# A change to a kernel

A Trainium2 kernel in raw Bass. Each change is traced through the code before it is run; then its result is given, and at the end why.

## The inputs

From the reference program:

~~~python
D_MODEL = 1024
BATCH = 1
SEQ = 2048
DEPTH = 1
MEM_LEN = 256
SB_HEADS = 4
SB_HEAD_DIM = 128
SB_WIDTH = SB_HEADS * SB_HEAD_DIM
Q_BLOCK = 128
POOL_WINDOWS = (2, 4, 8, 16)
POOL_GROUPS = 4
POOL_GROUP_DIM = 128
POOL_WIDTH = POOL_GROUPS * POOL_GROUP_DIM
LRU_BLOCKS = 8
LRU_BLOCK_DIM = 64
LRU_WIDTH = LRU_BLOCKS * LRU_BLOCK_DIM
CONV_WIDTH = 4
LRU_C = 8.0
XA_HEADS = 4
XA_HEAD_DIM = 128
XA_WIDTH = XA_HEADS * XA_HEAD_DIM
N_BRANCH = 4
BRANCH_WIDTH = 512
DN_ALPHA = (2 * DEPTH) ** 0.25
DN_BETA = (8 * DEPTH) ** -0.25
LN_EPS = 1e-5
SPLIT_SIZES = (SB_WIDTH, SB_WIDTH, SB_WIDTH, SB_WIDTH, POOL_WIDTH, POOL_WIDTH, LRU_WIDTH, LRU_WIDTH, XA_WIDTH, XA_WIDTH, N_BRANCH * D_MODEL)
IN_WIDTH = 10 * 512 + N_BRANCH * D_MODEL
kernel_name = 'hybrid_stickbreak_pool_rglru_memxattn'
_drawn_inputs = setup_inputs
def setup_inputs(seed: int = 0) -> dict:
    key = jax.random.key(seed)
    ks = jax.random.split(key, 20)
    f32 = jnp.float32
    nrm = lambda k, shape, fan_in, mult=1.0: jax.random.normal(k, shape, f32) * (fan_in ** -0.5) * mult
    x = jax.random.normal(ks[0], (BATCH, SEQ, D_MODEL), f32)
    mem = jax.random.normal(ks[1], (BATCH, MEM_LEN, D_MODEL), f32)
    w_in = nrm(ks[2], (DEPTH, D_MODEL, IN_WIDTH), D_MODEL)
    w_pool = nrm(ks[3], (DEPTH, POOL_GROUPS, POOL_GROUP_DIM, POOL_GROUP_DIM), POOL_GROUP_DIM)
    pool_scale = 1.0 + 0.02 * jax.random.normal(ks[4], (DEPTH, POOL_WIDTH), f32)
    conv_w = nrm(ks[5], (DEPTH, CONV_WIDTH, LRU_WIDTH), CONV_WIDTH)
    conv_b = 0.01 * jax.random.normal(ks[6], (DEPTH, LRU_WIDTH), f32)
    w_rg = nrm(ks[7], (DEPTH, LRU_BLOCKS, LRU_BLOCK_DIM, LRU_BLOCK_DIM), LRU_BLOCK_DIM)
    b_rg = 0.01 * jax.random.normal(ks[8], (DEPTH, LRU_WIDTH), f32)
    w_ig = nrm(ks[9], (DEPTH, LRU_BLOCKS, LRU_BLOCK_DIM, LRU_BLOCK_DIM), LRU_BLOCK_DIM)
    b_ig = 0.01 * jax.random.normal(ks[10], (DEPTH, LRU_WIDTH), f32)
    a_c = jax.random.uniform(ks[11], (DEPTH, LRU_WIDTH), f32, minval=0.9, maxval=0.999)
    sig = a_c ** (1.0 / LRU_C)
    lru_L = jnp.log(sig) - jnp.log1p(-sig)
    w_mem_kv = nrm(ks[12], (DEPTH, D_MODEL, 2 * XA_WIDTH), D_MODEL)
    w_branch = nrm(ks[13], (DEPTH, N_BRANCH, BRANCH_WIDTH, D_MODEL), BRANCH_WIDTH, DN_BETA)
    w_out = nrm(ks[14], (DEPTH, D_MODEL, D_MODEL), D_MODEL, DN_BETA)
    ln_g = 1.0 + 0.02 * jax.random.normal(ks[15], (DEPTH, D_MODEL), f32)
    ln_b = 0.02 * jax.random.normal(ks[16], (DEPTH, D_MODEL), f32)
    return {'x': x, 'mem': mem, 'w_in': w_in, 'w_pool': w_pool, 'pool_scale': pool_scale,
            'conv_w': conv_w, 'conv_b': conv_b, 'w_rg': w_rg, 'b_rg': b_rg, 'w_ig': w_ig, 'b_ig': b_ig,
            'lru_L': lru_L, 'w_mem_kv': w_mem_kv, 'w_branch': w_branch, 'w_out': w_out,
            'ln_g': ln_g, 'ln_b': ln_b}
def setup_inputs(seed=0):
    import zlib
    import numpy as np
    out = dict(_drawn_inputs(seed))
    spreads = {}
    factors = {'mem': 6.048,
     'pool_scale': 200.0,
     'conv_b': 200.0,
     'b_rg': 200.0,
     'b_ig': 200.0,
     'w_mem_kv': 5.701,
     'ln_g': 23.431,
     'ln_b': 23.421,
     'conv_w': 25.984,
     'w_rg': 64.0,
     'w_ig': 37.592,
     'lru_L': 44.536}
    for name, (base, spread) in spreads.items():
        noise = np.random.default_rng([zlib.crc32(name.encode()), seed]).standard_normal(out[name].shape)
        drawn = base * np.exp(spread * noise) if base else spread * noise
        out[name] = __import__('jax').numpy.asarray(drawn.astype(out[name].dtype))
    for name, factor in factors.items():
        out[name] = (out[name] * factor).astype(out[name].dtype)
    return out
~~~

## The kernel

This version passes the check below. Parts that the changes do not touch are left out, as marked.

~~~python
from contextlib import ExitStack
import concourse.bass as bass
from concourse import mybir
F32 = mybir.dt.float32
F32R = mybir.dt.float32r
ALU = mybir.AluOpType
ACT = mybir.ActivationFunctionType
AX_X = mybir.AxisListType.X
P = 128
SEQ = 2048
D = 1024
MEM = 256
HALVES = 2
T = SEQ // HALVES
C = 512
# ... lines 16 to 44 left out
WO0 = MEM_TILES + 2 * PAIRS
PIECES = 14
PRODUCTS = 7
B11, T1, B21, T2, B22, T3, T4 = range(0, 14, 2)
NU = 14
PLAIN = {B11: (0, 0), B11 + 1: (2, 0), B21: (4, 0), B21 + 1: (6, 0), B22: (4, 1), B22 + 1: (6, 1)}
PLACE = (0, 1, 2, 3, 8, 9, 4, 5, 6, 7, 10, 11, 12, 13)
SUM_ORDER = ((T1, T1 + 1, T3, T2, T4, T3 + 1, T2 + 1, T4 + 1), (T3, T3 + 1, T1, T1 + 1, T2, T2 + 1, T4, T4 + 1))
HI_ORDER = ((0, 1, 2, 3, 4, 10, 6, 5, 11, 7, 8, 9, 12, 13), (4, 5, 0, 1, 10, 11, 2, 3, 6, 7, 8, 9, 12, 13))
LO_ORDER = ((0, 1, 2, 3, 4, 6, 5, 7, 10, 8, 9, 11, 12, 13), (4, 5, 0, 1, 2, 3, 6, 7, 8, 9, 10, 11, 12, 13))
BLOCKS = C // P
HALF = C // 2
KEPT = 4
LAST, QUARTER = 896, D // 4
TURN, TAIL = 3, 5
LEAD = ((4, 4, 4, 4), (4, 2, 2, 2))
AHEAD, BESIDE = 6, 3
PROMPT = (4, 5, 8, 9)
def wait_if(engine, semaphore, count):
    if count > 0:
        engine.wait_ge(semaphore, count)
def steps_of(half):
    out = []
    for c in range(NC):
        own = half * NC + c
        for k in range(own, -1, -1):
            for j in range(BLOCKS):
                out.append((c, k, j, C - P * (j + 1) if k == own else 0, k == own, k == 0))
    return out
STEPS = [steps_of(h) for h in range(HALVES)]
NS = [len(s) for s in STEPS]
ENDS = [[max(i for i, step in enumerate(s) if step[0] == c) for c in range(NC)] for s in STEPS]
ND = NC * BLOCKS
def first_step(half, h):
    return half * HEADS * NS[0] + h * NS[half]
def first_group(half, h):
    return first_step(half, h) // BLOCKS
def diagonals(half, h, s):
    return (half * HEADS + h) * ND + sum(step[4] for step in STEPS[half][:s + 1])
def filling(half, h):
    g0 = half * PAIRS
    if h + 1 < HEADS:
        return [(g, i) for g in (g0 + 2 * h + 2, g0 + 2 * h + 3) for i in range(PIECES)]
    return [(g0 + M0, i) for i in range(PIECES)] + [(g0 + M0 + 1, i) for i in range(AHEAD)]
def beside(half, h):
    return [(g, i) for g, i in filling(half, h) if g % PAIRS != M0 + 1 or i < BESIDE]
def with_values(s):
    return s >= TAIL + 2 and s % BLOCKS in (0, BLOCKS - 1)
def share_of(half, h, s):
    if half and h + 1 == HEADS and 0 < s < 5:
        return 8
    return 1 + (s % BLOCKS == 0) if with_values(s) else 6 if half and s >= NS[half] else 4 if half else 2
def halves_filled(half, h, s):
    n = 2 * len(filling(half, h))
    whole = sum(share_of(half, h, t) for t in range(NS[half] + TAIL))
    part = sum(share_of(half, h, t) for t in range(min(s + 1, NS[half] + TAIL)))
    made = 2 * LEAD[half][h] + (n - 2 * LEAD[half][h]) * part // whole
    return made if half else made // 2 * 2
def filled(half, h, s):
    return halves_filled(half, h, s) // 2
def stage_of(g):
    l = g % PAIRS
    for name, first, n in (("head", 0, 0), ("merge", M0, 0), ("pool", POOL0, 1), ("merge", M1, 1), ("lru", LRU0, 2),
                           ("merge", M2, 2), ("xa", XA0, 3), ("merge", M3, 3)):
        if l >= first:
            found = name, n, l - first
    return found
def build(nc, xt, xrow, memt, w8, w4, wgate, wpool, prm, cst, ln_g, ln_b, out):
    with ExitStack() as ctx:
        base = (nc.sbuf_base + 31) // 32 * 32
        KIB = 1024
        def at(name, kib, shape, dt=F32):
            return nc.alloc_sbuf_tensor_at(name, [P] + shape, dt, offset=base + int(kib * KIB))
        def sem(name):
            return ctx.enter_context(nc.semaphore(name))
        XBH = [at(f"XBH{b}", 8 * PLACE[b], [2, C], F32R) for b in range(NU)]
        XBL = [at(f"XBL{b}", 8 * PLACE[b] + 4, [2, C], F32R) for b in range(NU)]
        XBS = {b: at(f"XBS{b}", 8 * PLACE[b] + 4, [2, C]) for b in range(NU) if b not in PLAIN}
        RAW = [at(f"RAW{p}", 112 + 4 * p, [KD, P]) for p in range(2)]
        WH1, WHS, WH2 = at("WH1", 120, [KD, P], F32R), at("WHS", 124, [2 * KD, P], F32R), at("WH2", 132, [4, P], F32R)
# ... lines 125 to 134 stand in the diff
        IDENT = at("IDENT", RC + 1, [P])
        NEVER = at("NEVER", RC + 1.5, [P])
        COUNT = at("COUNT", RC + 2, [len(WINDOWS), HALO])
        PRM = at("PRM", RC + 2.25, [KB, P_ALL])
        HSTATE = at("HSTATE", RC + 2.40625, [KB])
        LHALO = at("LHALO", RC + 2.46875, [KB, 4])
        PHALO = at("PHALO", RC + 2.53125, [KB, HALO])
        SM = at("SM", RC + 2.78125, [32])
        SM2 = at("SM2", RC + 2.90625, [64])
        STATS = at("STATS", RC + 3.15625, [TB, 12])
        ST = [at(f"ST{i}", R + 4 * i, [T]) for i in range(3)]
        STL = [at(f"STL{i}", R + 4 * i, [T], F32R) for i in range(3)]
        KHT = [at(f"KHT{i}", R + 12 + 4 * i, [T], F32R) for i in range(2)]
        QH = at("QH", R + 20, [T], F32R)
        QL = at("QL", R + 24, [T], F32R)
        QR = at("QR", R + 24, [T])
        SHARE = [at(f"SHARE{i}", R + 28 + 2 * i, [C]) for i in range(2)]
# ... lines 152 to 160 stand in the diff
        PS = [at(f"PS{i}", R + 32 + 4.0625 * i, [HALO + T]) for i in range(2)]
        PLH = at("PLH", R + 40.125, [T], F32R)
        PLL = at("PLL", R + 44.125, [T], F32R)
        PU = at("PU", R + 48.25, [HALO + T])
        PG = [at(f"PG{i}", R + 52.3125 + 4 * i, [T]) for i in range(2)]
        WPR = at("WPR", R, [HEADS, P])
# ... lines 167 to 178 stand in the diff
        PTH = [at(f"PTH{c}", R + k, [MEM // P, C], F32R) for c, k in enumerate((44, 60.25))]
        PTL = [at(f"PTL{c}", R + k, [MEM // P, C], F32R) for c, k in enumerate((0, 64.25))]
        XQL = at("XQL", R + 48, [T], F32R)
        XQR = at("XQR", R + 48, [T])
        AG = [at(f"AG{i}", R + 52 + 4 * i, [T]) for i in range(2)]
        PB = [at(f"PB{c}", R + 4 + 4 * c, [C // P * MEM]) for c in range(NC)]
        PB_LAST = [at(f"PBL{c}", R + k, [C // P * MEM]) for c, k in enumerate((32, 52))]
        KM = [at(f"KM{i}", R + 68.25 + i, [MEM], F32R) for i in range(2)]
        VM = [at(f"VM{i}", R + k, [MEM // P, P], F32R) for i, k in enumerate((70.25, 28))]
        WO = [[at(f"WO{i}H", 32 * i, [KD, C], F32R), at(f"WO{i}L", 32 * i + 16, [KD, C], F32R)] for i in range(2)]
        MERGED = at("MERGED", 64, [FT, T])
        MH = [at(f"MH{i}", 96 + 4 * i, [KD, P], F32R) for i in range(2)]
        ML = [at(f"ML{i}", 104 + 4 * i, [KD, P], F32R) for i in range(2)]
        LNG = at("LNG", R + 28, [D])
        LNB = at("LNB", R + 16, [D])
        RES = [at(f"RES{i}", R + k, [D]) for i, k in enumerate((20, 64.25, 24))]
        OR = [at(f"OR{i}", k, [KD, P]) for i, k in enumerate((112, 116, 120, 134, 124, 138, 128, 142))]
        XBE = {b: at(f"XBE{b}", R + k, [2, C]) for b, k in ((T3, 0), (T3 + 1, 12), (T1, 4), (T1 + 1, 8))}
        XRAW = [at(f"XRAW{j}", R + 32 + 8 * j, [2, T]) for j in range(KD // 2)]
        CRAW = at("CRAW", 96, [C_ALL])
        MW = at("MW", 32, [MEM_TILES, KD, P])
        MRAW = at("MRAW", R + 8, [KD, MEM])
        KMA = [at(f"KMA{i}", R + 24 + 4 * i, [HEADS, MEM], F32R) for i in range(2)]
        VMA = [at(f"VMA{i}", R + k, [HEADS, MEM // P, P], F32R) for i, k in enumerate((16, 64.25))]
        pk_q = nc.dram_tensor("pk_q", (HALVES, HEADS, P, T), F32).ap()
        pk_k = nc.dram_tensor("pk_k", (HEADS, P, SEQ // C, 2, C), F32).ap()
        pk_v = nc.dram_tensor("pk_v", (HEADS, P, SEQ // P, 2, P), F32).ap()
        pk_y = nc.dram_tensor("pk_y", (2, P, T), F32).ap()
        pk_t = nc.dram_tensor("pk_t", (NC, P, C // P * MEM), F32).ap()
        pk_m = nc.dram_tensor("pk_m", (FT, P, T), F32).ap()
        km_keep = nc.dram_tensor("km_keep", (2, P, HEADS * MEM), F32).ap()
        vm_keep = nc.dram_tensor("vm_keep", (2, P, HEADS * MEM), F32).ap()
        def bank(name, n=1):
            return ctx.enter_context(nc.psum_tensor(name, [P, n * C], F32))
        J = [bank(f"J{i}") for i in range(3)]
        ZZ, JX, AO = bank("ZZ", 2), bank("JX"), bank("AO", 2)
        Z0, Z1, ACC, OB = ZZ[:, 0:C], ZZ[:, C:2 * C], AO[:, 0:C], AO[:, C:2 * C]
        ZB, TB_ = [Z0, Z1], [JX, ACC]
        BR = [[Z0, Z1], [ACC, OB]]
        KBANK = [ACC, OB, JX, J[2]]
        ROWS = J + [JX, Z0, Z1, ACC, OB]
        LAST_ROWS = [ROWS[7], ROWS[0]]
        w_raw, w_hi, s_raw = [sem(f"w_raw{i}") for i in range(2)], sem("w_hi"), sem("s_raw")
        a_lo, s_lo, t_lo = sem("a_lo"), sem("s_lo"), sem("t_lo")
        pr_done, cp_done, ad_done = sem("pr_done"), sem("cp_done"), sem("ad_done")
        x_in, t_raw, x_hi, x_lo = [sem(f"x_in{i}") for i in range(KD // 2)], sem("t_raw"), sem("x_hi"), sem("x_lo")
        big_raw = [sem(f"big_raw{k}") for k in range(FT)]
        c_in, c_made, exp_l, small = sem("c_in"), sem("c_made"), sem("exp_l"), sem("small")
        m_in, mw_first = [sem(f"m_in{i}") for i in range(4)], sem("mw_first")
        mv_first, mv_second = sem("mv_first"), sem("mv_second")
        mk_hi, mk_kept = sem("mk_hi"), sem("mk_kept")
        mk_done, mk_free, mv_done, mv_free = sem("mk_done"), sem("mk_free"), sem("mv_done"), sem("mv_free")
        q_kept, k_kept, y_kept = sem("q_kept"), sem("k_kept"), sem("y_kept")
        v_kept = [sem("v_hi_kept"), sem("v_lo_kept")]
        k_hi, k_lo, q_in, q_hi, q_lo = sem("k_hi"), sem("k_lo"), sem("q_in"), sem("q_hi"), sem("q_lo")
        k_in, v_in = [sem(f"k_in{i}") for i in range(2)], sem("v_in")
        y_back = sem("y_back")
        v_tr, v_hi, v_blk = sem("v_tr"), sem("v_hi"), sem("v_blk")
        z_done, z_masked, share_done = sem("z_done"), sem("z_masked"), sem("share_done")
        scan_done, w_done, ones_made = sem("scan_done"), sem("w_done"), sem("ones_made")
        wt_done, wt_hi, wt_lo, pv_done = sem("wt_done"), sem("wt_hi"), sem("wt_lo"), sem("pv_done")
        sig, sil, y_f, y_hi, y_lo = sem("sig"), sem("sil"), sem("y_f"), sem("y_hi"), sem("y_lo")
        b_raw, b_hi, b_lo = [sem(f"b_raw{i}") for i in range(2)], sem("b_hi"), sem("b_lo")
        branch_done, gate_sig, mu_done, merged = sem("branch_done"), sem("gate_sig"), sem("mu_done"), sem("merged")
        m_kept, mb_in, m_back = [sem(f"m_kept{i}") for i in range(2)], [sem(f"mb_in{i}") for i in range(2)], sem("m_back")
        pw_in, pw_hi, pw_lo = sem("pw_in"), sem("pw_hi"), sem("pw_lo")
        pl_f, pl_hi, pl_lo, mix_done = sem("pl_f"), sem("pl_hi"), sem("pl_lo"), sem("mix_done")
        gw_in, xc_act, xc_f = sem("gw_in"), sem("xc_act"), sem("xc_f")
        gates_done, l_sig, l_act = sem("gates_done"), sem("l_sig"), sem("l_act")
        r_in, i_in, l_in = sem("r_in"), sem("i_in"), sem("l_in")
        l_var, l_root, l_scan = sem("l_var"), sem("l_root"), sem("l_scan")
        km_back, vm_back, xq_hi, xq_lo = sem("km_back"), sem("vm_back"), sem("xq_hi"), sem("xq_lo")
        sc_done, pt_hi, mx_done, ex_done = sem("sc_done"), sem("pt_hi"), sem("mx_done"), sem("ex_done")
        nm_done, pt_done, xo_done = sem("nm_done"), sem("pt_done"), sem("xo_done")
        pb_made, pb_kept, pt_in = sem("pb_made"), [sem(f"pb_kept{c}") for c in range(NC)], [sem(f"pt_in{c}") for c in range(NC)]
        wo_hi = sem("wo_hi")
        wo_dve, wo_pool = sem("wo_dve"), sem("wo_pool")
        mt_hi, mt_lod, mt_lop = sem("mt_hi"), sem("mt_lod"), sem("mt_lop")
        row_part, row_done, row_free, stat_done = sem("row_part"), sem("row_done"), sem("row_free"), sem("stat_done")
        xr_in, ln_in, var_done, std_done = [sem(f"xr_in{i}") for i in range(3)], sem("ln_in"), sem("var_done"), sem("std_done")
# ... lines 259 to 302 left out
        def dest(g):
# ... lines 304 to 311 left out
            if kind == "lru":
                return LU_[i % 2][:, 4:], LG[i % 2][:]
# ... lines 314 to 316 left out
        def _(sp):
# ... lines 318 to 336 left out
            def keep_keys(g):
                half, h = g // PAIRS, g % PAIRS // 2
                hh = half * HEADS + h
                for part, of in enumerate((KHT[h % 2], places(half, STL)[1])):
# ... lines 341 to 350 left out
            def load_k(half, h, i):
                n, k = first_group(half, h) + i, STEPS[half][BLOCKS * i][1]
                if i == 0:
                    sp.wait_ge(k_kept, 32 * (half * HEADS + h + 1))
                wait_if(sp, z_done, BLOCKS * (n - 1))
                sp.dma_start(KC[n % 2][:].bitcast(F32), pk_k[h, :, k ^ 1]).then_inc(k_in[n % 2], 16)
            def load_v(half, h, i):
                n, k = first_group(half, h) + i, STEPS[half][BLOCKS * i][1]
# ... lines 359 to 364 left out
                sp.dma_start(VC[:].bitcast(F32), pk_v[h, :, BLOCKS * (k ^ 1):BLOCKS * (k ^ 1) + BLOCKS]).then_inc(v_in, 16)
# ... lines 366 to 383 left out
            def attention(half, h):
# ... lines 385 to 387 left out
                for s in range(ns + TAIL + 1):
# ... lines 389 to 399 left out
                    elif BLOCKS < s <= ns and s % BLOCKS == 0:
                        load_v(half, h, s // BLOCKS - 1)
                    if BLOCKS <= s and s % BLOCKS == 0 and s + BLOCKS < ns:
                        load_k(half, h, s // BLOCKS + 1)
# ... lines 404 to 434 left out
            def order_gates(half, h):
# ... lines 436 to 445 left out
                for dst, src in ((LR[h][lower], first[lower]), (LR[h][upper], second[upper])):
# ... lines 447 to 543 left out
            for part, made in enumerate((mv_first, mv_second)):
# ... lines 545 to 569 left out
            for half in range(HALVES):
# ... lines 571 to 583 left out
                for n, first in enumerate((POOL0, LRU0, XA0)):
# ... lines 585 to 624 left out
        def _(pe):
# ... lines 626 to 712 left out
            def scores(half, h, s):
                gs = first_step(half, h) + s
                c, k, j, a, diag, end = STEPS[half][s]
                n = gs // BLOCKS
# ... lines 717 to 737 left out
            def values(half, h, i):
# ... lines 739 to 744 left out
                blocks = j + 2 if diag else BLOCKS
                for b in range(blocks):
                    q = P if diag and b == j + 1 else 0
                    mm = pass3(OB[:, j * P + q:j * P + HALF], (VC[:, BLOCKS - 1 - b, 0, :], VC[:, BLOCKS - 1 - b, 1, :]),
                               (WTH[:, gp % 2, b, q:HALF], WTL[:, gp % 2, b, q:HALF]), diag and j == 0 and b == 0)
                mm.then_inc(pv_done, 1)
            def attention(half, h):
# ... lines 752 to 754 left out
                for s in range(ns + TAIL + 1):
                    if s < ns:
                        scores(half, h, s)
                    first = with_values(s) and s < ns + TAIL and s % BLOCKS != 0
                    if first:
                        values(half, h, 2 * ((s - TAIL - 2) // BLOCKS))
                    for k in range(halves_filled(half, h, s - 1), halves_filled(half, h, s)):
                        piece(*fill[k // 2], (k % 2,))
                    if with_values(s) and s < ns + TAIL and not first:
                        values(half, h, 2 * ((s - TAIL - 2) // BLOCKS) + 1)
                    if 0 <= s - TURN < ns:
                        turned(half, h, s - TURN)
            def branch(half, n, i):
                for p in range(2):
# ... lines 769 to 771 left out
                    for k in range(KB):
                        if f == 0:
                            pe.wait_ge(y_lo, (half * NB + n) * KB + k + 1)
                        for m, (w, y) in enumerate(((BH, YH), (BH, YL), (BL, YH))):
# ... lines 776 to 904 left out
        def _(act):
# ... lines 906 to 1067 left out
            for part, made in enumerate((mw_first, big_raw[0])):
# ... lines 1069 to 1093 left out
            def shares(half, h, s):
# ... lines 1095 to 1101 left out
                nc.scalar.activation(KEEP[:, gs % 2, 1:n + 1], ZB[gs % 2][:, 0:n], ACT.Sigmoid, scale=-1.0
# ... lines 1103 to 1107 left out
            def turned_hi(half, h, s):
                gs = first_step(half, h) + s
                c, k, j, a, diag, end = STEPS[half][s]
                n = j + 1 if diag else BLOCKS
# ... lines 1112 to 1237 left out
            def gate_values(half, h):
# ... lines 1239 to 1243 left out
                for b, (dst, made) in enumerate(((Y[HEADS - 1], ZZ), (XC[(h + 1) % 2], AO))):
# ... lines 1245 to 1249 left out
            def decays(half, h):
                hh = half * HEADS + h
                last = h + 1 == HEADS
                if not last:
                    silu_of(half, 2, h, half * PAIRS + LRU0 + h, LG[h % 2][:])
                act.wait_ge(r_in, 32 * (hh + 1))
                r, nsp, once = LR[h][:], PRM[:, h, P_NSPH:P_NSPH + 1], PRM[:, h, P_NSP:P_NSP + 1]
# ... lines 1257 to 1261 left out
                nc.scalar.activation(LA[:], r, ACT.Exp, scale=nsp, bias=nsp).then_inc(l_act, 1)
                act.wait_ge(l_act, 3 * hh + 2)
                nc.scalar.activation(r, r, ACT.Exp, scale=once, bias=once).then_inc(l_act, 1)
                if last:
                    act.wait_ge(i_in, 32 * (hh + 1))
                    silu_of(half, 2, h, half * PAIRS + LRU0 + h, LG[h % 2][:])
            def root(half, h):
                table(SET_SQRT)
                act.wait_ge(l_var, half * HEADS + h + 1)
                r = LR[h][:]
# ... lines 1272 to 1385 left out
        def _(dve):
# ... lines 1387 to 1556 left out
            def remainder(half, h, s):
# ... lines 1558 to 1560 left out
                n, before = C - a, C - STEPS[half][s - BLOCKS][3]
                if h == 0 and s < 2:
                    dve.wait_ge(ones_made, half + 1)
                wait_if(dve, wt_done, gs - BLOCKS + 1)
                V_.tensor_tensor_scan(REST[:, j, 0:n + 1], KEEP[:, gs % 2, 0:n + 1], ZB[gs % 2][:, 0:1].broadcast_to([P, n + 1]),
                                      1.0 if diag else REST[:, j, before:before + 1], ALU.mult, ALU.bypass
                                      ).then_inc(scan_done, 1)
            def turned_lo(half, h, s):
                gs = first_step(half, h) + s
                c, k, j, a, diag, end = STEPS[half][s]
                n, p, q = j + 1 if diag else BLOCKS, gs // 2 % 2, slice(j % 2 * P, (j % 2 + 1) * P)
# ... lines 1572 to 1575 left out
                V_.tensor_tensor(WTL[:, p, 0:n, q], TB_[gs % 2][:, 0:n * P].rearrange("p (b q) -> p b q", q=P),
                                 WTH[:, p, 0:n, q].bitcast(F32), ALU.subtract).then_inc(wt_lo, 1)
            def output(half, h, c):
                dve.wait_ge(pv_done, 2 * (first_group(half, h) + (ENDS[half][c] + 1) // BLOCKS))
# ... lines 1580 to 1586 left out
            def attention(half, h):
                ns, fill = NS[half], beside(half, h)
                rest_queries(half, h)
                if h == 0:
                    V_.memset(KEEP[:, :, 0:1], 1.0).then_inc(ones_made, 1)
# ... lines 1592 to 1715 left out
            def variance(half, h):
                hh = half * HEADS + h
                dve.wait_ge(l_act, 3 * hh + 3)
                r = LR[h][:]
# ... lines 1720 to 1725 left out
            def recur(half, h):
# ... lines 1727 to 1729 left out
                r = LR[h][:]
                link(V_.scalar_tensor_tensor(r, r, 0.5 * ROOT_DOWN, LI[h][:], ALU.mult, ALU.mult))
                link(V_.tensor_copy(SM2[:, 0:1], HSTATE[:, h:h + 1]))
                link(V_.tensor_tensor_scan(LT[:], LA[:], r, SM2[:, 0:1], ALU.mult, ALU.add))
                V_.tensor_copy(HSTATE[:, h:h + 1], LT[:, T - 1:T]).then_inc(l_scan, 1)
                dve.wait_ge(l_scan, hh + 1)
            def recurred(half, h):
                dve.wait_ge(sil, (half * NB + 2) * KB + h + 1)
                for c in range(NC):
                    s = slice(c * C, (c + 1) * C)
                    V_.tensor_tensor(Y[h][:, s], LT[:, s], Y[h][:, s], ALU.mult).then_inc(y_f, 1)
# ... lines 1741 to 1815 left out
            for half in range(HALVES):
# ... lines 1817 to 1854 left out
                for h in range(HEADS):
                    hooks = {11: lambda: convolve(half, h)}
                    if h:
                        hooks[13] = lambda: (variance(half, h - 1), rest_of_second(g0 + LRU0 + h + 1),
                                             silu(half, 2, h - 1, LG[(h - 1) % 2][:]),
# ... lines 1860 to 1864 left out
                merge(half, 2, {1: lambda: recur(half, HEADS - 2), 5: lambda: recurred(half, HEADS - 2),
                                11: lambda: (variance(half, HEADS - 1),
                                             silu(half, 2, HEADS - 1, LG[(HEADS - 1) % 2][:])),
# ... lines 1868 to 2093 left out
def kernel(**inputs):
# ... lines 2095 to 2112 left out
    for r, name in enumerate(("w_rg", "w_ig")):
# ... lines 2114 to 2126 left out
    for g, w in enumerate(WINDOWS):
# ... lines 2128 to 2138 left out
~~~

## The check

Each version is built for the chip and then run in the instruction-level simulator with its race detector on. The run must end, and the outputs must be finite and agree with the reference within bounds. A version can fail by a data race, a semaphore race, a deadlock, NaN or inf, wrong values, a read of memory that it has not written, or a refusal by the build. The simulator fills memory that was never written with NaN and refuses most reads of bytes that still belong to an earlier tile.

## Change 1, to the kernel above

~~~diff
--- before.py
+++ after.py
@@ -125,10 +125,10 @@
         WL1, WLS, WL2 = at("WL1", 134, [KD, P], F32R), at("WLS", 138, [2 * KD, P], F32R), at("WL2", 146, [4, P], F32R)
         SR = at("SR", 138, [2 * KD, P])
         R = 148
-        RC = R + 71.25
+        RC = R + 71.3125
         Y = [at(f"Y{h}", R + k, [T]) for h, k in enumerate((20, 24, 12, 16))]
         YL = [at(f"YL{h}", R + k, [T], F32R) for h, k in enumerate((20, 24, 12, 16))]
-        B = R + 48.03125
+        B = R + 48.25
         BRAW = [at(f"BRAW{i}", B + 2 * i, [KB, P]) for i in range(2)]
         BH = [at(f"BH{i}", B + 4 + 2 * i, [KB, P], F32R) for i in range(2)]
         BL = [at(f"BL{i}", B + 8 + 2 * i, [KB, P], F32R) for i in range(2)]
@@ -152,9 +152,9 @@
         REST = at("REST", R + 32, [BLOCKS, C + 2])
         WTH = at("WTH", R + 40.03125, [2, BLOCKS, HALF], F32R)
         KC = [at(f"KC{i}", R + 48.03125 + 4 * i, [2, C], F32R) for i in range(2)]
-        KEEP = at("KEEP", R + 56.03125, [2, C + 2])
-        WTL = at("WTL", R + 60.0625, [2, BLOCKS, HALF], F32R)
-        VC = at("VC", R + 68.0625, [BLOCKS, 2, P], F32R)
+        KEEP = at("KEEP", R + 56.25, [2, C + 1])
+        WTL = at("WTL", R + 60.28125, [2, BLOCKS, HALF], F32R)
+        VC = at("VC", R + 68.28125, [BLOCKS, 2, P], F32R)
         GT = [ST[1], ST[2], ST[0], at("GT3", R + 28, [T])]
         YH = [at(f"YH{h}", R + k, [T], F32R) for h, k in enumerate((40, 32, 36, 44))]
         MB = [at(f"MB{i}", R + 60.25 + 4 * i, [T]) for i in range(2)]
@@ -167,12 +167,12 @@
         WPH = at("WPH", R + 2, [HEADS, P], F32R)
         WPL = at("WPL", R + 28, [HEADS, P], F32R)
         LI_ = [at(f"LI{i}", R + k, [T]) for i, k in enumerate((0, 4, 44.03125))]
-        LR_ = [at(f"LR{i}", R + k, [T]) for i, k in enumerate((28, 8, 52.0625))]
+        LR_ = [at(f"LR{i}", R + k, [T]) for i, k in enumerate((28, 8, 52.25))]
         LI, LR = [LI_[i] for i in (0, 1, 0, 2)], [LR_[i] for i in (0, 1, 0, 2)]
         XC = [at(f"XC{i}", R + 32 + 4 * i, [T]) for i in range(2)]
         LU_ = [at(f"LU{i}", R + k, [4 + T]) for i, k in enumerate((48.03125, 40))]
-        LG = [at(f"LG{i}", R + 52.0625 + 4 * i, [T]) for i in range(2)]
-        LA, LT = at("LA", R + 60.0625, [T]), at("LT", R + 64.0625, [T])
+        LG = [at(f"LG{i}", R + 52.25 + 4 * i, [T]) for i in range(2)]
+        LA, LT = at("LA", R + 60.25, [T]), at("LT", R + 64.25, [T])
         WGR = at("WGR", R + 68.25, [P])
         XQH = at("XQH", R + 32, [T], F32R)
         PR = [at(f"PR{c}", R + 36 + 4 * c, [C // P, MEM]) for c in range(NC)]
~~~

### Trace

1. Hunks in order, offsets in KiB past R unless said.
 - RC goes from 71.25 to 71.3125, moving IDENT through STATS by 64 bytes. B goes from 48.03125 to 48.25, moving BRAW, BH and BL.
 - KEEP goes from 56.03125 to 56.25, and its rows shrink from 514 to 513 words. WTL goes to 60.28125 and VC to 68.28125.
 - LR_[2] and LG[0] go to 52.25, LG[1] to 56.25, LA to 60.25 and LT to 64.25.
 - No semaphore, PSUM bank or loop changes.

2. KEEP's width. Does any printed access need word 513? ACT writes `KEEP[:, gs % 2, 1:n + 1]` and the scan reads `0:n + 1` with n = C - a. At j=0 of a diagonal group a=384, so n=128. At j=3 a=0, so n=512 and the slice is 0:513, exactly the row. Column 0 comes from `V_.memset(KEEP[:, :, 0:1], 1.0)`, which covers both rows under the new stride. Row 1 starts at byte 2052, a multiple of 4, so the fp32 operand is aligned. The input and output of the scan both have n+1 words. The width closes.

3. Attention layout in bytes. REST is 4*514*4 = 8224, covering 32..40.03125. WTH covers 40.03125..48.03125 and the KC pair 48.03125..56.03125. KEEP is 2*513*4 = 4104, covering 56.25..60.2578125. WTL is 8192, covering 60.28125..68.28125. VC is 4096, covering 68.28125..72.28125. IDENT is at RC+1 = 72.3125, and nothing else is allocated between RC and RC+1. With the old RC, IDENT would start at 72.25 under VC's last 32 bytes, so the RC move is needed and is enough. Every other constant is placed relative to RC and moves with it.

4. Top of memory. STATS starts at 148+71.3125+3.15625 = 222.46875 past `base`. Its first dimension TB and `nc.sbuf_base` are not printed, so the exact end cannot be formed. Growth is 64 bytes. A refusal would need a margin below that, which remains a small open risk.

5. Merge layout. BRAW covers 48.25..52.25, BH 52.25..56.25, BL 56.25..60.25. MB starts at 60.25, so BL only touches it. YH ends at 48. The three do not overlap.

6. Recurrence layout. LU_[0] is 1028 words, ending at 52.046875. LG[0] covers 52.25..56.25, LG[1] 56.25..60.25, LA 60.25..64.25, LT 64.25..68.25, and WGR starts at 68.25. LR[3] shares LG[0]'s bytes, as it did when both stood at 52.0625. For h=3 the gate is LG[1], which begins where LR[3] ends. BRAW ends at 52.25, so an early branch-weight load still misses LG[0] and LR[3]. BL[0] no longer touches LR[3].

7. Pool neighbours. PHALO's 256 bytes for four heads give HALO=16, so PU covers 48.25..52.3125 and PG 52.3125..60.3125. BRAW stops short of PG. BRAW[0] against PLL (44.125..48.125) was an overlap and is gone. BH[0] against PU and BL[0] against PG[0] overlapped before and overlap now. No new pair arises.

8. Memory-attention neighbours. AG covers 52..60 and XQL 48..52. BRAW[1] against AG[0], BH[1] against AG[1], and LR[3] against AG[1] were overlaps already, by 32, 32 and 64 bytes, so those pairs needed an order already. BL ends at 60.25, where PTH[1] begins. WTL now takes the first 32 bytes of KM[0] and WGR (both at 68.25). In the old layout VC covered these. The same `pass3` matmuls in `values` read VC and WTL, so an order that releases VC from its last reader also releases WTL. The reverse direction crosses from one half to the next head phase, through PE's later work.

9. KEEP against MB[0] is a new pair: 60.25..60.2578125, words 511 and 512 of row 1. Can a merge write reach MB[0] before the last scan? WTL and MB[0] shared bytes before, so the MB write already had to follow the last `values`, and those matmuls use weights that come after the scans through `scan_done` and `wt_done`. The first branch product also needs `y_lo` of the last head. That direction closes.
 Can half 1's row-1 KEEP write at s=3 (n=512) overtake half 0's last use of MB[0]? XRAW[3] occupies 56..64 and already covers both. If it is reloaded for half 1, as `x_in` suggests, its load must follow MB[0]'s use, and its data is needed before the head projections and any score. The reload lines are left out. PTH[1] and LA against KEEP's last 8 bytes have the same distance.

10. BRAW[1] against KC[1] is another new pair: 52.03125..52.25, or 224 bytes. Before, BRAW matched KC[0] exactly. Half 0 ends with group 11 and half 1 with group 39, both odd, so KC[1] is the last key buffer read. A branch load released after only the second-last group (z_done 44 in half 0) would now overwrite live keys. A load released after all 48 is safe.
 The SP lines that load BRAW are left out. The printed order helps: SP calls the last `load_v` at s = ns. VC has one buffer, so that load has to follow the previous group's values. For half 0, head 3, ns=12: the values of that previous group (i=1 in `load_v`) run at s=11 and s=12, after PE issued `scores` for s=11. The Trainium skill states that matmuls complete in program order, so their `pv_done` implies KC[1] is fully read. Any BRAW load after that `load_v` is ordered. One slipped in before it without waiting for all 48 could race, and no printed line shows one.

11. Weighing. All printed extents fit, no index leaves the narrower KEEP, and most phase overlaps are old pairs or disappear. The riskiest new access is the DMA into BRAW[1] over KC[1]'s first 224 bytes. It closes if the load follows the last `load_v`, by the in-order PE argument. The 8 bytes of KEEP under MB[0] come next, closed by the scan-to-weights-to-values chain and by XRAW[3]. If something fails, a data race on BRAW[1] is the likeliest form, but the printed lines favour a pass.

Verdict before the run: it passes the check (chance of passing: 82 in 100).

### Result

The version passed the check. It also gave the right result on a Trainium2 chip.

## Why change 1 passed

A near version failed with a data race:

~~~text
RaceCondition: Single-core race (core 0)
WRITE(BL1_107) without proper synchronization with prior op READ(WTL_136) which is PE instruction #1366, but this WRITE is only synchronized with PE instructions through #1364.
Prior Instruction I-3413 :  PE Matmult out=[dt.float32@AO_set+512:[[1024, 128], [1, 256]]] in=[dt.float32r@WTL_136_set:[[2048, 128], [1, 256]], dt.float32r@VC_137_set+768:[[1024, 128], [1, 128]]] start_tensor_calc=False stop_tensor_calc=True tile_size=(128, 128) tile_position=(0, 0) 
[cut]
~~~

From that version to this one:

~~~diff
--- before.py
+++ after.py
@@ -126,5 +126,5 @@
         SR = at("SR", 138, [2 * KD, P])
         R = 148
-        RC = R + 71.25
+        RC = R + 71.3125
         Y = [at(f"Y{h}", R + k, [T]) for h, k in enumerate((20, 24, 12, 16))]
         YL = [at(f"YL{h}", R + k, [T], F32R) for h, k in enumerate((20, 24, 12, 16))]
@@ -153,7 +153,7 @@
         WTH = at("WTH", R + 40.03125, [2, BLOCKS, HALF], F32R)
         KC = [at(f"KC{i}", R + 48.03125 + 4 * i, [2, C], F32R) for i in range(2)]
-        KEEP = at("KEEP", R + 56.03125, [2, C + 2])
-        WTL = at("WTL", R + 60.0625, [2, BLOCKS, HALF], F32R)
-        VC = at("VC", R + 68.0625, [BLOCKS, 2, P], F32R)
+        KEEP = at("KEEP", R + 56.25, [2, C + 1])
+        WTL = at("WTL", R + 60.28125, [2, BLOCKS, HALF], F32R)
+        VC = at("VC", R + 68.28125, [BLOCKS, 2, P], F32R)
         GT = [ST[1], ST[2], ST[0], at("GT3", R + 28, [T])]
         YH = [at(f"YH{h}", R + k, [T], F32R) for h, k in enumerate((40, 32, 36, 44))]
~~~

The place that could most easily break is the border between the merge buffers and attention's low weights. `BL` starts at B + 8 and each buffer is 2 KiB. With `B = R + 48.25`, BL1 covers R+58.25 to R+60.25. `WTL = at("WTL", R + 60.28125, ...)` starts 32 bytes later, so the two share no byte.

The near version already had that B, since the diff does not touch it, but kept WTL at R+60.0625. There BL1's last 192 bytes lay on WTL. Its message names that pair: the WRITE of BL1 was ordered with PE only through #1364, while PE #1366, a matmul of `values`, still read WTL. The original kernel was safe because BL1 ended at R+60.03125, 32 bytes below WTL.

Moving WTL pushes VC to end at R+72.28125. `RC = R + 71.3125` puts IDENT at R+72.3125; the old RC would leave 32 bytes of IDENT under VC. KEEP's 4104 bytes end at R+60.2578125, below WTL.

The deciding rule comes from the message: buffers whose bytes overlap need an order between write and earlier read. The offsets come from the code.

The trace in hindsight. Steps 3 and 5 hold the deciding numbers, WTL from 60.28125 and BL up to 60.25, but never set them side by side; BL was compared only with MB, YH and other phases' buffers. The pair that the near run broke is therefore not named. That the version was built settles step 4's space doubt; the simulator pass settles, for the simulator, step 9's KEEP bytes under MB[0] and step 10's BRAW[1] over KC[1]. Steps 4, 8, 9 and 10 rested partly on left-out lines, and step 10's load order was an inference. The chip result was right as well, which does not by itself prove those orders.

To carry over. When hand-placed SBUF buffers of one phase are shifted, compare each new end with the buffers of the neighbouring phase that start just above it, and check for an order wherever a new overlap appears.
